# A change to a kernel

A Trainium2 kernel in raw Bass. Each change is traced through the code before it is run; then its result is given, and at the end why.

## The inputs

From the reference program:

~~~python
D_MODEL = 1024
BATCH = 1
SEQ = 512
DEPTH = 1
DEC_BATCH = 8
DEC_SEQ = 1
PAST_LEN = 4096
PAGE_SIZE = 128
HEAD_DIM = 64
W_MIX = D_MODEL
W_ATT = W_MIX // 2
W_MLSTM = W_MIX - W_ATT
H_ATT = W_ATT // HEAD_DIM
H_MLSTM = W_MLSTM // HEAD_DIM
DILATIONS = ((128, 1), (512, 4), (2048, 16))
MAX_WINDOW = 2048
ATT_BLOCK = 128
ROPE_THETA = 10000.0
CONV_W = 4
MLSTM_CHUNK = 64
PEER_HEADS = 8
PEER_NKEYS = 128
PEER_EXPERTS = PEER_NKEYS * PEER_NKEYS
PEER_DKEY = 256
PEER_TOPK = 16
PEER_BLOCK = 256
PROJ_SIZES = (W_ATT, W_ATT, W_ATT, 2 * W_MLSTM, W_MLSTM, 2 * H_MLSTM, W_MLSTM)
PROJ = sum(PROJ_SIZES)
EPS = 1e-6
NEG = -1e30
kernel_name = 'hymba_dilated_mlstm_peer_step'
_drawn_inputs = setup_inputs
def setup_inputs(seed: int = 0) -> dict:
    key = jax.random.key(seed)
    ks = jax.random.split(key, 24)
    f32 = jnp.float32
    def nrm(k, shape, scale):
        return scale * jax.random.normal(k, shape, f32)
    wb = min(MAX_WINDOW, PAST_LEN)
    forget_bias = jnp.linspace(3.0, 6.0, H_MLSTM, dtype=f32)
    b_gates = jnp.concatenate([nrm(ks[8], (DEPTH, H_MLSTM), 0.1),
                               forget_bias[None, :] + nrm(ks[9], (DEPTH, H_MLSTM), 0.1)], axis=-1)
    return {
        'x_prompt': nrm(ks[0], (BATCH, SEQ, D_MODEL), 1.0),
        'x_sample': nrm(ks[1], (DEC_BATCH, DEC_SEQ, D_MODEL), 1.0),
        'cache_attn_k': nrm(ks[2], (DEPTH, DEC_BATCH, wb, H_ATT, HEAD_DIM), 1.0),
        'cache_attn_v': nrm(ks[3], (DEPTH, DEC_BATCH, wb, H_ATT, HEAD_DIM), 1.0),
        'state_mlstm_C': nrm(ks[4], (DEPTH, DEC_BATCH, H_MLSTM, HEAD_DIM, HEAD_DIM), 0.1),
        'state_mlstm_n': nrm(ks[5], (DEPTH, DEC_BATCH, H_MLSTM, HEAD_DIM), 0.1),
        'state_mlstm_m': nrm(ks[6], (DEPTH, DEC_BATCH, H_MLSTM), 0.5),
        'state_mlstm_conv': nrm(ks[7], (DEPTH, DEC_BATCH, CONV_W - 1, 2 * W_MLSTM), 1.0),
        'norm1_g': 1.0 + nrm(ks[10], (DEPTH, D_MODEL), 0.02),
        'w_in': nrm(ks[11], (DEPTH, D_MODEL, PROJ), D_MODEL ** -0.5),
        'att_qnorm_g': 1.0 + nrm(ks[12], (DEPTH, HEAD_DIM), 0.02),
        'att_knorm_g': 1.0 + nrm(ks[13], (DEPTH, HEAD_DIM), 0.02),
        'b_gates': b_gates,
        'mlstm_conv_w': nrm(ks[14], (DEPTH, CONV_W, 2 * W_MLSTM), CONV_W ** -0.5),
        'mlstm_conv_b': nrm(ks[15], (DEPTH, 2 * W_MLSTM), 0.02),
        'mlstm_norm_g': 1.0 + nrm(ks[16], (DEPTH, W_MLSTM), 0.02),
        'w_out': nrm(ks[17], (DEPTH, W_MIX, D_MODEL), W_MIX ** -0.5),
        'norm2_g': 1.0 + nrm(ks[18], (DEPTH, D_MODEL), 0.02),
        'peer_w_query': nrm(ks[19], (DEPTH, D_MODEL, PEER_HEADS * PEER_DKEY), D_MODEL ** -0.5),
        'peer_qnorm_g': 1.0 + nrm(ks[20], (DEPTH, PEER_DKEY), 0.02),
        'peer_subkeys': nrm(ks[21], (DEPTH, PEER_HEADS, 2, PEER_NKEYS, PEER_DKEY // 2), (PEER_DKEY // 2) ** -0.5),
        'peer_u': nrm(ks[22], (DEPTH, PEER_EXPERTS, D_MODEL), D_MODEL ** -0.5),
        'peer_v': nrm(ks[23], (DEPTH, PEER_EXPERTS, D_MODEL), PEER_HEADS ** -0.5),
    }
def setup_inputs(seed=0):
    import zlib
    import numpy as np
    out = dict(_drawn_inputs(seed))
    spreads = {}
    factors = {'att_qnorm_g': 7.507,
     'att_knorm_g': 2.824,
     'mlstm_norm_g': 2.905,
     'norm2_g': 3.147,
     'peer_qnorm_g': 3.573}
    for name, (base, spread) in spreads.items():
        noise = np.random.default_rng([zlib.crc32(name.encode()), seed]).standard_normal(out[name].shape)
        drawn = base * np.exp(spread * noise) if base else spread * noise
        out[name] = jnp.asarray(drawn.astype(out[name].dtype))
    for name, factor in factors.items():
        out[name] = (out[name] * factor).astype(out[name].dtype)
    return out
~~~

## The kernel

This version passes the check below. Parts that the changes do not touch are left out, as marked.

~~~python
import math
import concourse.bass as bass
from concourse import mybir
F32 = mybir.dt.float32
BF16 = mybir.dt.bfloat16
U32 = mybir.dt.uint32
ALU = mybir.AluOpType
ACT = mybir.ActivationFunctionType
AX = mybir.AxisListType
P = 128
D = 1024
KT = D // P
SEQ = 512
DB = 8
NT = SEQ + DB
HALF = NT // 2
NPT = SEQ // P
NTT = NPT + 1
H = 8
DH = 64
WID = H * DH
CW = 4
TOPK = 16
NKEYS = 128
EPS = 1e-6
NEG = -1e30
LOWEST = -3.0e38
NCACHE = 2048
DIL = ((128, 1), (512, 4), (2048, 16))
GC = 4
# ... lines 31 to 37 stand in the diff
NQUADS = DENSE // 4
NPAIRS = NQUADS // 2
PRING = 4
RING = 5
NSC = 16
TROWS = 10
SSLOTS = DB * H * TOPK // P
XSLOTS = SSLOTS + EXTRA * H * TOPK // P
TSLOTS = XSLOTS + H * TOPK
BATCH = 4
# ... lines 48 to 55 stand in the diff
assert TILE_FIRST[NG] == TSLOTS and TSLOTS % BATCH == 0
WRING = 4
SEAM = NG - 2
EARLY_ROWS = 3
LAST_EVEN = (NG - 1) * GC - 1
UP_ROWS = 9
def paced(s):
    return max(0, KT * (NG - 2) * (s - UP_ROWS) // (TSLOTS - UP_ROWS) - 3)
COLT = 32
UPCOLS = (slice(0, DENSE), slice(DENSE, NT))
UPBANK = 512
ODD_ON_ACT = (1, 3, 7)
X_IN = (32, 16, 16, 16)
WARM = 10
AT_EXP = 21
AT_TABLES = 24
AT_GATES = 27
AT_WEIGH = 52
AT_EARLY = 55
# ... lines 75 to 104 left out
def psum_plan():
# ... lines 106 to 114 left out
    for n in range(0, len(att), 2):
        u += [("S", *at) for at in att[n + 2:n + 4]] + [("PT", *at) for at in att[n:n + 2]]
# ... lines 117 to 135 left out
    return {key: n for n, key in enumerate(u)}
def trunk_and_peer(nc, I, O):
# ... lines 138 to 164 left out
    def put(name, shape, dt, off):
        return nc.alloc_sbuf_tensor_at(name, shape, dt, offset=off)
    HT = KT * NT * 4
    a0 = base
    xT = put("xT", [P, KT, NT], F32, a0)
    hs0 = a0 + HT
    h_hi = put("h_hi", [P, KT, NT], BF16, hs0)
    h_lo = put("h_lo", [P, KT, NT], BF16, hs0 + HT // 2)
    ig, lf, fx, ax, lfm, cumB, nrow, mrow = [put(n, [H, NT], F32, hs0 + 2080 * k) for k, n in enumerate(
        ["ig", "lf", "fx", "ax", "lfm", "cumB", "nrow", "mrow"])]
    rates = put("rates", [H, GATED + SEQ], F32, hs0 + 2080 * 2)
    since, until = rates[:, 0:GATED], rates[:, GATED:GATED + SEQ]
    c0 = hs0 + HT
    tables = put("tables", [P, 4, GATED], BF16, c0)
    s_int = put("s_int", [DB * H, 3, TOPK], U32, c0 + 4160)
    s_lists = put("s_lists", [DB * H, 3, TOPK], F32, c0 + 4352)
    s_vrow, s_arow, s_gate = s_lists[:, 0, :].bitcast(U32), s_lists[:, 1, :].bitcast(U32), s_lists[:, 2, :]
    s_tmp = put("s_tmp", [DB * H, 2, TOPK], F32, c0 + 4672)
    s_who = put("s_who", [DB * H, 1], F32, c0 + 4800)
    s_junk = put("s_junk", [DB * H, DB], F32, c0 + 4864)
# ... lines 185 to 192 stand in the diff
    carried = put("carried", [P, H // 2, GATED], F32, c0)
    sSc = put("sSc", [P, 3, DB, H], F32, c0 + 6144)
    PTs = put("PTs", [P, 192], F32, c0 + 6912)
    dP = put("dP", [64, H], F32, c0 + 7680)
    Pd = put("Pd", [DB, H], F32, c0 + 7712)
    k0 = c0 + 4 * NT * 4
    const = put("const", [P, C_END], F32, k0)
    par = put("par", [P, P_END], F32, k0 + C_END * 4)
    s_acc = put("s_acc", [P, D], F32, k0 + 9216)
    ones = put("ones", [P, P], F32, k0 + (C_END + P_END + 1024) * 4)
    st = put("stats", [P, 384], F32, k0 + (C_END + P_END + 1024 + 128) * 4)
    e0 = k0 + (C_END + P_END + 1024 + 128 + 384) * 4
    token_eps, token_rms, token_eps1 = st[:, 328:333], st[:, 333:338], st[:, 338:343]
    final = st[:, 343:375]
    nv, na, ny = st[:, 192:232], st[:, 232:272], st[:, 272:312]
    ident = const[:, C_IDENT:C_IDENT + P]
    iota = const[:, C_IOTA:C_IOTA + P]
    column = const[:, C_COL:C_END].rearrange("p (b c) -> p b c", c=DB)
    maskt = const[:, C_MASK:C_MASK + SEQ]
    causal = const[:, C_CAUSAL:C_CAUSAL + P]
# ... lines 213 to 219 stand in the diff
    kT = put("kT", [P, 4, SEQ], F32, hs0)
    qrow = [put(f"qrow{b}", [P, WID], F32, hs0 + 8192 + 2048 * b) for b in range(3)]
    nM = [put(f"nM{h}", [P, SEQ], F32, B0 + 8320 + 2048 * h if h < 4 else hs0 + 2048 * (h - 4)) for h in range(H)]
    C0 = B0 + HT
    sqT = put("sqT", [P, KT, NT], F32, C0)
    mqkT = put("mqkT", [P, KT, NT], F32, C0)
    hraw = put("hraw", [P, NTT, WID], F32, C0)
    ht = put("ht", [P, WID], F32, C0 + 12288)
    SS = put("SS", [64, 385], F32, C0 + 14336)
    qg = [put(f"qg{b}", [P, 2, NT], F32, C0 + 4160 * b) for b in range(2)]
    qsq = [put(f"qsq{b}", [P, 2, NT], F32, C0 + 8320 + 4160 * b) for b in range(2)]
    kv = [put(f"kv{b}", [P, 3, WID], F32, C0 + 6144 * b) for b in range(2)]
    qks = [put("qks0", [DB, WID], F32, C0 + 12288)]
    D0 = C0 + HT
    qkT = put("qkT", [P, KT, NT], F32, D0)
    mixM = put("mixM", [P, 4, NT], F32, D0 + HT // 2)
    E0 = D0 + HT
    zq = put("zq", [P, NTT, WID], F32, E0)
    zk = put("zk", [P, NTT, WID], F32, E0 + 10240)
    qT = put("qT", [P, NPT, 4, P], F32, E0)
    mixA = put("mixA", [P, 4, NT], F32, B0)
    dtok = put("dtok", [DB, WID], F32, C0 + 14336)
    ktok = put("ktok", [P, NPT, WID], F32, E0 + 10240)
    dm = [put(f"dm{b}", [P, NPT, P], F32, at) for b, at in enumerate((C0 + 10240, E0 + 18432))]
    F0 = E0 + 20480
    zv = put("zv", [P, NTT, WID], F32, F0)
    Cst = put("Cst", [DH + 1, H, DH], F32, F0 + 4096)
    sgo = put("sgo", [P, NTT, WID], F32, F0 + 10240)
    skT = put("skT", [P, 2 * H, P], F32, F0 + 10240)
    mv1 = put("mv1", [P, NTT, H, DH + 1], F32, F0 + 20480)
    G0 = F0 + 20480 + 10400
# ... lines 251 to 257 left out
    msq, mtmp = [put(n, [P, NT], F32, G0 + 8192 + 2080 * k) for k, n in enumerate(["msq", "mtmp"])]
    Dd = [put(f"Dd{h}", [P, NPT, P], F32, (C0 if h < 4 else G0) + 2048 * (h % 4)) for h in range(H)]
    sdm = [put(f"sdm{b}", [P, NPT, P], F32, G0 + 8192 + 2048 * b) for b in range(4)]
    qs = [put(f"qs{b}", [P, GATED], F32, G0 + 16384 + 1536 * b) for b in range(2)]
    Cc = put("Cc", [P, NPT, H // 2, DH + 1], F32, E0)
# ... lines 263 to 270 left out
    kv.append(put("kv4", [P, 3, WID], F32, F0 + 14336))
# ... lines 272 to 276 left out
    assert X0 + 2048 <= nc.sbuf_usable_end, (X0 + 2048 - nc.sbuf_usable_end)
    vals = [put(f"vals{b}", [P, 2, TOPK], F32, E0 + 128 * b) for b in range(2)]
    ixs = [put(f"ixs{b}", [P, 2, TOPK], U32, E0 + 256 + 128 * b) for b in range(4)]
    CI = [put(f"CI{b}", [P, TOPK], U32, E0 + 768 + 64 * b) for b in range(2)]
    abu = put("abu", [P, 2, TOPK], U32, E0 + 896)
    abf = put("abf", [P, 2, TOPK], BF16, E0 + 1024)
    ranks16 = put("ranks16", [P, TOPK, TOPK], BF16, E0 + 1088)
    Ssb = [put(f"Ssb{b}", [P, 2, P], F32, G0 + 4096 + 1024 * b) for b in range(NSC)]
    msq2 = put("msq2", [P, NT], F32, E0 + 1600)
    msq8 = put("msq8", [1, DB, H], F32, E0 + 3712)
    hn = [put(f"hn{b}", [P, NT], F32, D0 + 8192 + 2080 * b) for b in range(4)]
    sq2T = put("sq2T", [P, KT, NT], F32, G0 + 3776)
    sq2sum = put("sq2sum", [P, NT], F32, E0 + 18048)
    qss = put("qss", [P, P], F32, E0 + 3968)
    rest = put("rest", [P, 2, P], F32, E0 + 4672)
    crest = put("crest", [P, TOPK * TOPK], F32, E0 + 5696)
    t_tmp = put("t_tmp", [P, 2, H * TOPK], F32, E0 + 5696)
    t_int = put("t_int", [P, 2, H * TOPK], U32, E0 + 6720)
    cand = put("cand", [P, TOPK, TOPK], F32, E0 + 6720)
    SC = put("SC", [P, NTT, P], F32, E0 + 7744)
    gt = put("gt", [P, NTT, P], F32, E0 + 10304)
    idx = put("idx", [P, NTT, 2, P], F32, E0 + 12864)
    M0 = F0 + 20480
    eq = [put(f"eq{b}", [P, 2, TOPK, TOPK], BF16, M0 + 1024 * b) for b in range(2)]
    ixf = put("ixf", [P, 2, TOPK], F32, M0 + 2048)
    picked = put("picked", [P, 2, TOPK, TOPK], F32, M0 + 2176)
    fold8 = put("fold8", [P, 2, 8, TOPK], F32, M0 + 4224)
    fold4 = put("fold4", [P, 2, 4, TOPK], F32, M0 + 5248)
    fold2 = put("fold2", [P, 2, 2, TOPK], F32, M0 + 5760)
    qz = put("qz", [P, 2, H, 64], F32, D0)
    qzsq = put("qzsq", [P, 2, 64], F32, D0 + 4096)
    u_raw = [put(f"u_raw{b}", [P, KT, GC * P], F32, W0 + 16384 * (1 - b)) for b in range(2)]
    u_hi = [put(f"u_hi{b}", [P, KT, GC * P], BF16, (F0, B0)[b]) for b in range(2)]
# ... lines 310 to 315 stand in the diff
    stage = [put(f"stage{b}", [P, NKEYS, TB], F32, T0 + 16384 * b) for b in range(2)]
    oneR = [put(f"oneR{b}", [P, 4, P, 2], BF16, T0 + 32768 + 2048 * b) for b in range(PRING)]
    assert T0 + 32768 + 2048 * PRING <= W0
    v_raw = [put(f"v_raw{b}", [P, GC, D], F32, (T0, W0 + 16384)[b]) for b in range(2)]
    v_hi = [put(f"v_hi{b}", [P, GC, D], BF16, (T0 + 16384, W0)[b]) for b in range(2)]
    v_lo = [put(f"v_lo{b}", [P, GC, D], BF16, (T0 + 24576, W0 + 8192)[b]) for b in range(2)]
    a_early = [put(f"a_early{b}", [P, GC, GATED], F32, T0 + 6144 * b) for b in range(2)]
    g_early = [put(f"g_early{b}", [P, NBLK, GC, TB], F32, T0 + 12288 + 6144 * b) for b in range(3)]
    w_early = [put(f"w_early{b}", [P, 2, GC, GATED], BF16, T0 + 12288 + 6144 * b) for b in range(3)]
    w_hl = [put(f"w_hl{b}", [P, 2, GC, GATED], BF16, at) for b, at in enumerate((E0 + 12288, F0, E0, E0 + 6144))]
    w_f = [put(f"w_f{b}", [P, GATED], F32, T0 + 38912 + 1536 * b) for b in range(2)]
    g_up = [put(f"g_up{b}", [P, NBLK, GC, TB], F32, E0 + 6144 * b) for b in range(2)]
    w_up = [put(f"w_up{b}", [P, 2, GC, GATED], BF16, (D0 + 1024, T0 + 32768)[b]) for b in range(2)]
    trow = [put(f"trow{b}", [P, D], F32, at) for b, at in enumerate(
        [c0, k0 + 1024, k0 + 5120, D0 + 8192, D0 + 12288] + [hs0 + 4096 * k for k in range(4)] + [C0])]
    t_acc = put("t_acc", [P, D], F32, B0 + 12288)
    x_acc = put("x_acc", [P, D], F32, B0)
    x_lists = put("x_lists", [P, 3, P], F32, T0 + 40960)
    x_vrow, x_arow, x_gate = x_lists[:, 0, :].bitcast(U32), x_lists[:, 1, :].bitcast(U32), x_lists[:, 2, :]
    assert T0 + 40960 + 1536 <= W0
    upair = [pa[:, 2 * b:2 * b + 2, :].rearrange("p f t -> p (f t)")[:, UPBANK - UPCOLS[0].stop:UPBANK + NT - UPCOLS[1].start]
             for b in range(2)]
    gbank = [pa[:, 4 + b, :] for b in range(4)]
    ybank = [pa[:, m, :] for m in range(KT)]
    d_qk = nc.dram_tensor("d_qk", (2, DB, WID), F32).ap()
    d_v = nc.dram_tensor("d_v", (DB, WID), F32).ap()
    d_q = nc.dram_tensor("d_q", (DB, WID), F32).ap()
    d_n = nc.dram_tensor("d_n", (H, SEQ), F32).ap()
    d_since = nc.dram_tensor("d_since", (H, GATED), F32).ap()
    d_g = nc.dram_tensor("d_g", (2, DB, H), F32).ap()
    d_new = nc.dram_tensor("d_new", (DB, H), F32).ap()
    d_h = nc.dram_tensor("d_h", (P, 32), F32).ap()
    d_gate = nc.dram_tensor("d_gate", (NBLK, P, NKEYS, TB), F32).ap()
    d_act = nc.dram_tensor("d_act", (NG, P, GC, GATED), F32).ap()
    d_w = nc.dram_tensor("d_w", (NG, P, 2 * GC * GATED), BF16).ap()
    d_acts = nc.dram_tensor("d_acts", (NKEYS * P * KEPT, 1), F32).ap()
    v_rows = I["v"].rearrange("g p (c d) -> (g p c) d", d=D)
    def sems(names):
        return [sem(n) for n in names.split()]
    x_in = [sem(f"x_in{k}") for k in range(KT // 2)]
    par_in, const_in, wg_in, cst_in = sems("par_in const_in wg_in cst_in")
    w_in = [sem(f"w_in{b}") for b in range(2)]
    kv_in = [sem(f"kv_in{b}") for b in range(5)]
    dve, act_o, pool_o = sems("dve_order act_order pool_order")
    ones_set, sq_done, h_done, head_squares, ax_done, ln_done, lf_done, m_done, enm_done = sems(
        "ones_set sq_done h_done head_squares ax_done ln_done lf_done m_done enm_done")
    conv_done, silu_done, kscaled, conv_out = sems("conv_done silu_done kscaled conv_out")
    rope_done, new_done, kp_out, vp_out, m_out = sems("rope_done new_done kp_out vp_out m_out")
    att_exp, att_inv, att_pv, att_out = sems(
        "att_exp att_inverse att_pv att_out")
    ml_diag, ml_exp, ml_wk, ml_norm = sems("ml_diag ml_exp ml_wk ml_norm")
    q_in = [sem(f"query_row_in{b}") for b in range(3)]
    n_in = [sem(f"row_maxima_in{half}") for half in range(2)]
    wa_made, wa_added = sems("attention_out_made attention_out_added")
    scr_g, scr_qk, scr_v = sems("scr_g scr_qk scr_v")
    sml_in, ss_in, h4_in, c_in = sems("sml_in ss_in h4_in c_in")
    k_used, s_neg, s_exp, s_prob, v_weighted, v_used = sems(
        "k_used s_neg s_exp s_prob v_weighted v_used")
    ms_ready, ms_exp, ms_made, ms_out, Cp_out = sems("ms_ready ms_exp ms_made ms_out Cp_out")
    sq2_done, h2_done, hn_done, hhi_done, hs_done, ms_rows = sems(
        "sq2_done h2_done hn_done hhi_done hs_done mean_square_rows")
    g_sub, g_exp, tb_done, tb_high = sems("g_sub g_exp tb_done tb_high")
    qz_zero, s_used, rank_steps, one_hot, looked = sems("qz_zero scores_used rank_steps one_hot_ranks looked_up")
    tb_made, tb_read, gl_one, gl_L, gl_mm, gl_ev = sems(
        "tb_made tb_read gl_one gl_L gl_mm gl_ev")
    g_stored, a_stored, as_stored = ([sem(f"{n}{b}") for b in range(2)] for n in ("g_stored", "a_stored", "as_stored"))
    u_in, v_in, early_in = ([sem(f"{n}{b}") for b in range(2)] for n in ("u_in", "v_in", "early_in"))
    early_steps, early_stored = sems("early_weighed_then_low early_stored")
    uhi_done, ulo_done, vhi_done, vlo_done = sems("uhi_done ulo_done vhi_done vlo_done")
    a_made, a_gelu, w_prod, whi_done, wlo_done, w_used, y_made, y_added = sems(
        "a_made a_gelu w_prod whi_done wlo_done w_used y_made y_added")
    s_steps, s_rows_set, s_moved, s_made, s_out = sems(
        "sample_steps sample_rows_set sample_lists_moved sample_made sample_out")
    t_weighed, t_added = sems("tile_weighed tile_added")
    gu_in, w_stored = ([sem(f"{n}{b}") for b in range(2)] for n in ("gates_up_in", "w_stored"))
    ww_in = [sem(f"w_in_again{b}") for b in range(WRING)]
    t_row_in = [sem(f"tile_row_in{b}") for b in range(TROWS)]
    t_dots_in = [sem(f"tile_dots_in{b}") for b in range(DOTS)]
# ... lines 394 to 400 stand in the diff
            self.eng, self.order, self.count = eng, order, {}
        def __call__(self, ins, signal=None):
            s = signal or self.order
            self.count[s.name] = self.count.get(s.name, 0) + 1
            ins.then_inc(s, 1)
            self.eng.wait_ge(s, self.count[s.name])
        def release(self, ins, key):
            release(ins, key)
            emptied(self.eng, key)
    ATT = [(i, h) for i in range(NPT) for h in range(H)]
    UNITS = [(h, i, P) for h in range(H) for i in range(NPT)] + [(H, NPT, DB * H)]
    TILE = [(P, H * TOPK)] * NPT + [(DB * H, TOPK)]
    LASTS = {"mqk0": ("mqk", 3, 1), "mqk1": ("mqk", 7, 1), "wo0": ("wo", 3, 1), "wo1": ("wo", 7, 1)}
    LASTS.update(q=("qk8",), k=("k", NPT - 1), v=("vm8",), mv=("mv", NPT - 1), mo=("mo", NPT - 1))
    LASTS.update({f"wq{g}": ("wq", 4 * g + 3, 1) for g in range(4)})
    def cache_slot(m):
        return (0, 1, 4)[m % 3] if m < DB else m % 4
    def cache_arrived(eng, m):
        loads = sum(cache_slot(n) == cache_slot(m) for n in range(m + 1))
# ... lines 420 to 426 left out
    with nc.allow_non_contiguous_dma(reason="a few hundred small elements of the decode batch"), block as blk:
        @blk.sync
        def _(sp):
# ... lines 430 to 435 left out
            def load_cache(m):
# ... lines 437 to 445 left out
                for g3, (_, dil) in enumerate(DIL):
# ... lines 447 to 472 left out
            sp.wait_ge(ms_made, 2)
            sp.dma_start(O["Cs"], Cs[:, :, :]).then_inc(ms_out, 16)
            sp.dma_start(O["ns"], sml[0:P:2, 256:320]).then_inc(ms_out, 16)
            sp.dma_start(O["ms"], sml[0:P:2, 320:321]).then_inc(ms_out, 16)
            for m in range(DB + 4, 2 * DB):
                load_cache(m)
            sp.wait_ge(v_used, DB)
            sp.wait_ge(n_in[0], 64)
            for n in range(7, len(WGROUPS)):
                load_weights(n)
                if n == 9:
                    sp.dma_start(skT[:, :, :], I["sk"]).then_inc(const_in, 16)
            def load_u(g):
                if g >= 2:
                    sp.wait_ge(ulo_done, 4 * (g - 1))
                sp.dma_start(u_raw[g % 2][:, :, :].rearrange("p k e -> p (k e)"), I["uT"][g]).then_inc(u_in[g % 2], 16)
            def store_activations(g):
                if g < SEAM:
                    sp.wait_ge(a_gelu, GC * (g + 1))
                else:
                    sp.wait_ge(a_gelu, kept_at(g, GC - 1))
                if g < EARLY:
                    sp.dma_start(d_act[g], act_f[g % 2][:, :, 0:GATED]).then_inc(a_stored[g % 2], 16)
                kept = d_acts[GC * P * KEPT * g:GC * P * KEPT * (g + 1), :].rearrange("(c p b) o -> p c (b o)", p=P, b=KEPT)
                sp.dma_start(kept, act_f[g % 2][:, :, DENSE:NT]).then_inc(as_stored[g % 2], 16)
            def load_gates_up(g):
                if g >= EARLY + 2:
                    sp.wait_ge(w_prod, GC * (g - EARLY - 1))
                sp.dma_start(g_up[g % 2][:, :, :, :], d_gate[:, :, GC * g:GC * (g + 1), :].rearrange(
                    "a p e t -> p a e t")).then_inc(gu_in[g % 2], 16)
            def store_w(g):
                sp.wait_ge(wlo_done, GC * (g - EARLY + 1))
                sp.dma_start(d_w[g], w_up[g % 2][:, :, :, :].rearrange("p x c t -> p (x c t)")
                             ).then_inc(w_stored[g % 2], 16)
            def store_gates(n):
                sp.wait_ge(gl_ev, min((n + 1) * QUADS, NQUADS))
                sp.dma_start(d_gate[n], stage[n % 2][:, :, :]).then_inc(g_stored[n % 2], 16)
            def load_v(j):
                if j >= 2:
                    sp.wait_ge(vlo_done, 4 * (j - 1))
                sp.dma_start(v_raw[j % 2][:, :, :].rearrange("p c d -> p (c d)"), I["v"][j]).then_inc(v_in[j % 2], 16)
            def load_early(e):
                if e >= 2:
                    sp.wait_ge(early_steps, 2 * (e - 1))
                if e >= 3:
                    sp.wait_ge(early_stored, 16 * (e - 2))
                sp.wait_ge(a_stored[e % 2], 16 * (e // 2 + 1))
                sp.dma_start(g_early[e % 3][:, :, :, :], d_gate[:, :, GC * e:GC * (e + 1), :].rearrange(
                    "a p e t -> p a e t")).then_inc(early_in[e % 2], 16)
                sp.dma_start(a_early[e % 2][:, :, :], d_act[e]).then_inc(early_in[e % 2], 16)
            def store_early(e):
                sp.wait_ge(early_steps, 2 * (e + 1))
                sp.dma_start(d_w[e], w_early[e % 3][:, :, :, :].rearrange("p x c t -> p (x c t)")
                             ).then_inc(early_stored, 16)
            def load_w(j):
                if j >= WRING:
                    sp.wait_ge(w_used, KT * (j - WRING + 1))
                if j >= EARLY:
                    sp.wait_ge(w_stored[j % 2], 16 * ((j - EARLY) // 2 + 1))
                sp.dma_start(w_hl[j % WRING][:, :, :, :].rearrange("p x c t -> p (x c t)"), d_w[j]
                             ).then_inc(ww_in[j % WRING], 16)
            arrived(sp, LASTS["wq2"])
            load_u(0)
            arrived(sp, LASTS["wq3"])
            load_u(1)
            for n in range(NKEYS):
                if n % GC == 1 and n // GC + 2 < NG:
                    load_u(n // GC + 2)
                if n % GC == GC - 1 and n // GC < SEAM:
                    store_activations(n // GC)
                if n in (SEAM * GC, SEAM * GC + 1):
                    store_activations(n - SEAM * GC + SEAM)
                for pair in gate_pairs_at(n):
                    if pair % (QUADS // 2) == QUADS // 2 - 1 or pair == NPAIRS - 1:
                        store_gates(pair // (QUADS // 2))
                if n == AT_WEIGH:
                    for b in range(2):
                        sp.wait_ge(g_stored[b], 16 * (NBLK // 2))
                    load_early(0)
                    load_gates_up(EARLY)
                    load_early(1)
                    load_gates_up(EARLY + 1)
                e = early_at(n, 3)
                if e is not None:
                    if e + 2 < EARLY:
                        load_early(e + 2)
                    store_early(e)
                if n == AT_V:
                    sp.wait_ge(early_stored, 16 * EARLY)
                    load_v(0)
                    load_w(0)
                if n % GC == 1 and n // GC + 1 >= EARLY + 2 and n // GC + 1 < NG:
                    load_gates_up(n // GC + 1)
                if n % GC == 2 and EARLY <= n // GC - 1 < SEAM:
                    store_w(n // GC - 1)
                if n == NKEYS - GC - 2:
                    sp.wait_ge(ulo_done, 4 * (NG - 1))
                    load_v(1)
            sp.wait_ge(a_made, made_at(NKEYS - 1))
            load_w(1)
            for j in range(2, NG):
# ... lines 574 to 582 left out
        def _(pool):
# ... lines 584 to 621 left out
            for half in range(2):
                for t in range(2):
                    pool.dma_start(sml[half:P:2, t * DH:(t + 1) * DH],
                                   d_qk[t].rearrange("b (h d) -> (b h) d", h=H)).then_inc(sml_in, 16)
                for t in range(2):
                    pool.dma_start(sml[half:P:2, 160 + t:161 + t],
# ... lines 628 to 691 left out
            pool.memset(qss[:, :], 0.0)
            pool.memset(qz[:, :, :, :], 0.0).then_inc(qz_zero, 1)
            for s, v in ((m_out, 16), (vp_out, VP_OUT), (kp_out, KP_OUT), (Cp_out, CP_OUT), (ms_out, MS_OUT)):
                pool.wait_ge(s, v)
            for u, (h, i, r) in enumerate(UNITS):
                P4 = lambda x: x.then_inc(pool_o, 1)
                pool.wait_ge(one_hot, u + 1)
                P4(pool.tensor_copy(ixf[0:r, :, :], ixs[u % 4][0:r, :, :]))
                pool.wait_ge(pool_o, SQUARES + 5 * u + 1)
                P4(pool.tensor_tensor(picked[0:r], eq[u % 2][0:r], ixf[0:r, :, :].unsqueeze(3).to_broadcast(
                    [r, 2, TOPK, TOPK]), ALU.mult))
                for n, (src, dst) in enumerate(((picked, fold8), (fold8, fold4), (fold4, fold2))):
                    w = 8 >> n
                    pool.wait_ge(pool_o, SQUARES + 5 * u + 2 + n)
                    P4(pool.tensor_tensor(dst[0:r], src[0:r, :, 0:w, :], src[0:r, :, w:2 * w, :], ALU.add))
                pool.wait_ge(pool_o, SQUARES + 5 * u + 5)
                pool.tensor_tensor(idx[0:r, i, :, (h % H) * TOPK:(h % H + 1) * TOPK], fold2[0:r, :, 0, :],
                                   fold2[0:r, :, 1, :], ALU.add).then_inc(looked, 1)
                pool.wait_ge(looked, u + 1)
# ... lines 711 to 722 stand in the diff
                    pool.wait_ge(t_weighed, b - DOTS + 1)
                pool.indirect_dma_start(t_dots[:, s:s + 1], None, d_acts, bass.IndirectOffsetOnAxis(
                    ap=t_arow[:, s:s + 1], axis=0)).then_inc(t_dots_in[b % DOTS], 16)
            def slot_row(s):
                if s >= TROWS:
                    pool.wait_ge(t_added, s - TROWS + 1)
                pool.indirect_dma_start(trow[s % TROWS][:, :], None, v_rows, bass.IndirectOffsetOnAxis(
                    ap=t_vrow[:, s:s + 1], axis=0)).then_inc(t_row_in[s % TROWS], 16)
            pool.wait_ge(s_moved, MOVED)
            pool.wait_ge(a_gelu, kept_at(SEAM, 0))
            for s in range(EARLY_ROWS):
                slot_row(s)
            for b in range(2):
                pool.wait_ge(as_stored[b], 16 * (NG // 2))
                pool.wait_ge(a_stored[b], 16 * (EARLY // 2))
            for s in range(LEAD + EARLY_ROWS):
                slot_dot(s)
            pool.wait_ge(a_gelu, made_at(LAST_EVEN))
            slot_row(EARLY_ROWS)
# ... lines 742 to 748 left out
            for s in range(UP_ROWS, TSLOTS):
# ... lines 750 to 752 left out
                if s + LEAD < TSLOTS:
                    slot_dot(s + LEAD)
        @blk.scalar
        def _(act):
# ... lines 757 to 805 left out
            for n, key in enumerate((("sq",), ("sk",))):
# ... lines 807 to 841 left out
            for n, (i, h) in enumerate(ATT):
# ... lines 843 to 906 left out
            def gelu(n):
                g, c = n // GC, n % GC
                act.wait_ge(a_made, made_at(n))
                if c == 0 and g >= 2:
                    if g - 2 < EARLY:
                        act.wait_ge(a_stored[g % 2], 16 * (g // 2))
# ... lines 913 to 915 left out
                cols = slice(0, NT if g < SEAM else DENSE)
                A(act_f[g % 2][:, c, cols], upair[n % 2][:, cols], ACT.Gelu).then_inc(a_gelu, 1)
            def gelu_kept(g):
                act.wait_ge(w_prod, GC * (g - 1 - EARLY))
                act.wait_ge(as_stored[g % 2], 16 * (g // 2))
                for c in range(GC):
                    act.wait_ge(a_made, kept_at(g, c))
                    A(act_f[g % 2][:, c, DENSE:NT], gbank[c][:, 0:KEPT], ACT.Gelu).then_inc(a_gelu, 1)
            def evacuate(q):
                n = q // QUADS
                if q % QUADS == 0 and n >= 2:
                    act.wait_ge(g_stored[n % 2], 16 * (n // 2))
                act.wait_ge(gl_mm, q + 1)
                at = 4 * (q % QUADS)
                A(stage[n % 2][:, :, at:at + 4], gbank[q % 4].rearrange("p (t e) -> p e t", t=4), ACT.Copy
# ... lines 931 to 937 left out
            def w_high_up(i):
# ... lines 939 to 942 left out
                A(w_up[g % 2][:, 0, c, :], w_f[i % 2][:, :], ACT.Copy).then_inc(whi_done, 1)
            def weighed_high(e):
                act.wait_ge(early_steps, 2 * e + 1)
                A(w_early[e % 3][:, 0, :, :], a_early[e % 2][:, :, :], ACT.Copy).then_inc(act_o, 1)
# ... lines 947 to 966 left out
            for n in range(NKEYS):
# ... lines 968 to 970 left out
                if n % GC == GC - 1 and n // GC + 2 < NG:
# ... lines 972 to 988 left out
            act.wait_ge(ulo_done, 4 * NG)
            for j in range(1, NG):
                v_high(j)
        @blk.vector
        def _(v):
# ... lines 994 to 1030 left out
            for n, dst in enumerate((ig, fx)):
                for f in range(2):
                    at = COLT * (2 * n + f)
                    t = slice(f * HALF, (f + 1) * HALF)
                    ins = tt(dst[:, t], bk[at:at + H, 0:HALF], rstd[at:at + H, t], ALU.mult)
# ... lines 1036 to 1193 left out
            for n, (i, h) in enumerate(ATT):
# ... lines 1195 to 1234 left out
            def heads_out(pair):
# ... lines 1236 to 1243 left out
                for x, h in enumerate(hs):
# ... lines 1245 to 1323 left out
            at = {}
            def step(name, ins):
                at[name] = len(at) + 1
                ins.then_inc(rank_steps, 1)
            def after(name):
                v.wait_ge(rank_steps, at[name])
# ... lines 1330 to 1471 left out
            for i in range(NTT):
                r, n = TILE[i]
                after(("total", i))
                step(("share", i), v.reciprocal(nv[0:r, i * H:i * H + n // TOPK], nv[0:r, i * H:i * H + n // TOPK]))
            for i in range(NTT):
                after(("share", i))
# ... lines 1478 to 1489 left out
            sdo(v.tensor_copy(t_gate[:, XSLOTS:TSLOTS], gt[:, NPT - 1, :]))
            sdo(v.tensor_tensor_reduce(t_tmp[:, 1, :], ident, iota, 1.0, float(EXTRA), ALU.mult, ALU.add, t_who[:, :]))
            sdo(ts(t_tmp[:, 0, :], second, float(KEPT), t_who[:, :], ALU.mult, ALU.add))
            sdo(stt(t_arow[:, XSLOTS:TSLOTS], first, float(KEPT * P), t_tmp[:, 0, :], ALU.mult, ALU.add))
# ... lines 1494 to 1499 left out
            sdo(stt(t_vrow[:, XSLOTS:TSLOTS], second, float(GC), t_tmp[:, 0, :], ALU.mult, ALU.add))
# ... lines 1501 to 1503 left out
            sdo(ts(t_who[tail, :], t_who[tail, :], -float(P), None, ALU.add))
            sdo(ts(t_tmp[tail, 0, :], second, float(KEPT), t_who[tail, :], ALU.mult, ALU.add))
# ... lines 1506 to 1513 left out
            sdo(v.tensor_reduce(xsel[:, :], ident.rearrange("p (h t) -> p t h", t=EXTRA), AX.X, ALU.add))
# ... lines 1515 to 1517 left out
            sdo(ts(s_who[:, :], s_who[:, :], float(EXTRA + P), None, ALU.add))
# ... lines 1519 to 1527 left out
            sdo(v.tensor_copy(seld2[0:n64, :], seld))
            sdo(v.tensor_copy(t_gate[0:n64, 0:SSLOTS], s_gate[:, 0:SSLOTS]))
            sdo(v.tensor_copy(t_arow[0:n64, 0:SSLOTS], s_arow[:, 0:SSLOTS]))
            sdo(v.tensor_copy(t_vrow[0:n64, 0:SSLOTS], s_vrow[:, 0:SSLOTS]), s_rows_set)
# ... lines 1532 to 1546 left out
                    "p (q t) -> p q t", q=4).unsqueeze(2).to_broadcast([P, 4, P, 2])
                tt(oneL[u % 2][:, :, :, :], keys, each(0), ALU.is_equal).then_inc(gl_one, 1)
                if u >= PRING:
                    v.wait_ge(gl_mm, 2 * (u - PRING + 1))
                tt(oneR[u % PRING][:, :, :, :], keys, each(1), ALU.is_equal)
                v.wait_ge(gl_one, u + 1)
                for part in range(2):
                    tt(gateL[u % PRING][:, part, :, :, :], oneL[u % 2][:, :, :, :], each(2 + part), ALU.mult
                       ).then_inc(gl_L, 1)
            def v_low(g, s):
                v.wait_ge(vhi_done, g * GC + s + 1)
                if g >= 2 and s == 0:
                    v.wait_ge(w_used, KT * (g - 1))
                tt(v_lo[g % 2][:, s, :], v_raw[g % 2][:, s, :], v_hi[g % 2][:, s, :], ALU.subtract).then_inc(vlo_done, 1)
            def weigh_up(i):
                g, c = EARLY + i // GC, i % GC
                v.wait_ge(a_gelu, made_at(EARLY * GC + i))
                if c == 0:
                    v.wait_ge(gu_in[g % 2], 16 * ((g - EARLY) // 2 + 1))
                if i >= 2:
                    v.wait_ge(wlo_done, i - 1)
                tt(w_f[i % 2][:, :].rearrange("p (a t) -> p a t", a=NBLK),
                   act_f[g % 2][:, c, 0:GATED].rearrange("p (a t) -> p a t", a=NBLK), g_up[g % 2][:, :, c, :],
                   ALU.mult).then_inc(w_prod, 1)
            def w_low_up(i):
                g, c = EARLY + i // GC, i % GC
                v.wait_ge(whi_done, i + 1)
                tt(w_up[g % 2][:, 1, c, :], w_f[i % 2][:, :], w_up[g % 2][:, 0, c, :], ALU.subtract).then_inc(wlo_done, 1)
            def weigh_early(e):
                v.wait_ge(early_in[e % 2], 32 * (e // 2 + 1))
                split = lambda x: x.rearrange("p c (a t) -> p c a t", a=NBLK)
                tt(split(a_early[e % 2][:, :, :]), split(a_early[e % 2][:, :, :]),
                   g_early[e % 3][:, :, :, :].rearrange("p a c t -> p c a t"), ALU.mult).then_inc(early_steps, 1)
            def early_rest(e):
                v.wait_ge(act_o, len(ODD_ON_ACT) + 2 + e + 1)
                tt(w_early[e % 3][:, 1, :, :], a_early[e % 2][:, :, :], w_early[e % 3][:, 0, :, :], ALU.subtract
                   ).then_inc(early_steps, 1)
            def slot_row(s):
                if s % BATCH == 0:
                    b = s // BATCH
                    v.wait_ge(t_dots_in[b % DOTS], 16 * BATCH * (b // DOTS + 1))
                    if s == 0:
                        v.wait_ge(s_moved, MOVED)
                    sdo(tt(t_wts[:, s:s + BATCH], t_dots[:, s:s + BATCH], t_gate[:, s:s + BATCH], ALU.mult), t_weighed)
                v.wait_ge(t_row_in[s % TROWS], 16 * (s // TROWS + 1))
                acc = s_acc if s < SSLOTS else x_acc if s < XSLOTS else t_acc
                if s in (0, SSLOTS, XSLOTS):
# ... lines 1594 to 1601 left out
            for n in range(6 * GC, NKEYS):
                if n // GC + 1 < NG - 1:
                    u_low(n // GC + 1, n % GC)
                if n == SEAM * GC:
                    for s in range(4):
                        u_low(NG - 1, s)
# ... lines 1608 to 1610 left out
                if i == 1:
                    v.wait_ge(s_moved, MOVED)
# ... lines 1613 to 1630 left out
            for j in range(2, NG):
# ... lines 1632 to 1642 left out
        def _(pe):
            def product(dst, pairs, key=None, each=None):
                for n, (l, r) in enumerate(pairs):
# ... lines 1646 to 1657 left out
            def gates(k):
                pe.wait_ge(h_done, k + 1)
                for n in range(2):
                    for f in range(2):
                        at = COLT * (2 * n + f)
                        mm = pe.matmul(bk[at:at + H, 0:HALF], wg[:, k, n * H:(n + 1) * H], hT[:, k, halves[f]],
# ... lines 1664 to 1686 left out
            for n, src in enumerate((msq, rstd)):
# ... lines 1688 to 1694 left out
            def sample_pair(key, first, second):
                wa, wb = weights_arrived(pe, first), weights_arrived(pe, second)
                bk = claim(pe, key)
                for k in range(KT):
                    for at, w in ((0, wa), (COLT, wb)):
                        mm = pe.matmul(bk[at:at + DB, :], hT[:, k, SEQ:NT], w[:, k, :],
# ... lines 1701 to 1711 left out
            for n, key in enumerate((("sq",), ("sk",))):
# ... lines 1713 to 1718 left out
            for x, src in enumerate((arow, enm, until)):
# ... lines 1720 to 1763 left out
            def values(n):
                (i, h), at = ATT[n], slice(ATT[n][1] // 2 * P, (ATT[n][1] // 2 + 1) * P)
# ... lines 1766 to 1769 left out
                for j in range(i + 1):
                    for x in range(2):
                        mm = pe.matmul(acc[i % 2][DH * x:DH * (x + 1), at], zv[:, j, (h + x) * DH:(h + x + 1) * DH],
# ... lines 1773 to 1793 left out
            for n, (i, h) in enumerate(ATT):
# ... lines 1795 to 1833 left out
            def numerators(pair):
# ... lines 1835 to 1841 left out
                for i in range(NPT):
                    out = slice(i * (DH + 1), (i + 1) * (DH + 1))
                    for x, h in enumerate(hs):
                        mm = pe.matmul(bks[x][:, out], sdm[h % 4][:, i, :], mv1[:, i, h, :], start=True, stop=(i == 0))
                    for x, h in enumerate(hs):
# ... lines 1847 to 1945 left out
            def up(n):
# ... lines 1947 to 1951 left out
                for k in range(KT):
                    for x, (w, hs) in enumerate(((u_hi, h_hi), (u_hi, h_lo), (u_lo, h_hi))):
# ... lines 1954 to 1959 left out
            def up_kept(g):
                pe.wait_ge(ulo_done, g * 4 + 4)
                pe.wait_ge(gl_ev, NQUADS)
                for c in range(GC):
                    if g > SEAM:
                        pe.wait_ge(a_gelu, kept_at(SEAM, c))
                    for k in range(KT):
                        for x, (w, hs) in enumerate(((u_hi, h_hi), (u_hi, h_lo), (u_lo, h_hi))):
# ... lines 1968 to 1970 left out
            def transposed_tables():
                pe.wait_ge(looked, len(UNITS))
                for i in range(NPT - 1):
                    pe.wait_ge(tb_done, i + 1)
                    for x, src in enumerate((idx[:, i, 0, :], idx[:, i, 1, :], gt[:, i, :])):
# ... lines 1976 to 2008 left out
            for g in range(NG):
                pe.wait_ge(vlo_done, g * GC + GC)
                if g < SEAM:
                    pe.wait_ge(ww_in[g % WRING], 16 * (g // WRING + 1))
                    wt = w_hl[g % WRING]
                else:
                    pe.wait_ge(wlo_done, LATE_KEYS)
                    wt = w_up[g % 2]
                for m in ((4, 5, 6, 7, 0, 1, 2, 3) if g == 0 else range(KT)):
                    if g == 0 and m in (0, 2):
                        pe.wait_ge(a_gelu, made_at(NKEYS - 2 + m // 2))
                    for c in range(GC):
                        for x, (w, z) in enumerate(((v_hi, 0), (v_hi, 1), (v_lo, 0))):
                            mm = pe.matmul(ybank[m][:, 0:DENSE], w[g % 2][:, c, m * P:(m + 1) * P], wt[:, z, c, 0:DENSE],
                                           start=(g == 0 and c == 0 and x == 0),
                                           stop=(g == NG - 1 and c == GC - 1 and x == 2))
                    if g == NG - 1:
                        pe.wait_ge(t_added, TSLOTS)
                        product(ybank[m][:, DENSE:GATED], [(x_acc[:, m * P:(m + 1) * P], xsel[:, :])])
                        turn(ybank[m][:, GATED:SEQ], t_acc[:, m * P:(m + 1) * P], P).then_inc(y_made, 1)
                    else:
                        mm.then_inc(w_used, 1)
                    if g == NG - 1 and m == 3:
                        pe.wait_ge(y_added, 1)
                        for k in range(KT):
                            mm = product(ybank[0][:, k * DB:(k + 1) * DB], [(s_acc[:, k * P:(k + 1) * P], seld2[:, :])])
                        mm.then_inc(s_made, 1)
def constants():
# ... lines 2037 to 2049 left out
    for at, fn in ((C_COS, np.cos), (C_SIN, np.sin)):
        t = fn(ang.astype(np.float64)).astype(np.float32).reshape(NTT, P, 32)
        c[:, at:at + 160] = t.transpose(1, 0, 2).reshape(P, 160)
# ... lines 2053 to 2059 left out
def kernel(x_prompt, x_sample, cache_attn_k, cache_attn_v, state_mlstm_C, state_mlstm_n, state_mlstm_m,
# ... lines 2061 to 2072 left out
    at = dict(q=0, k=WID, v=2 * WID, mqk0=3 * WID, mqk1=4 * WID, mv=5 * WID, mo=6 * WID + 16)
    wo, wq = np.asarray(w_out)[0], np.asarray(peer_w_query)[0]
    groups = []
    for g in WGROUPS:
        if g in at:
            groups.append(w[:, at[g]:at[g] + 512])
# ... lines 2079 to 2095 left out
    ins = dict(
# ... lines 2097 to 2105 left out
        uT=A(np.asarray(peer_u)[0].reshape(NG, GC * P, KT, P).transpose(0, 3, 2, 1).reshape(NG, P, KT * GC * P)),
        v=A(np.asarray(peer_v)[0].reshape(NG, GC, P, D).transpose(0, 2, 1, 3).reshape(NG, P, GC * D)),
# ... lines 2108 to 2115 left out
    I = {n: nc.dram_tensor(f"in_{n}", a.shape, mb.dt.from_np(a.dtype), kind="ExternalInput").ap() for n, a in ins.items()}
    O = {n: nc.dram_tensor(f"out_{n}", s, F32, kind="ExternalOutput").ap() for n, s in outs.items()}
# ... lines 2118 to 2130 left out
~~~

## The check

Each version is built for the chip and then run in the instruction-level simulator with its race detector on. The run must end, and the outputs must be finite and agree with the reference within bounds. A version can fail by a data race, a semaphore race, a deadlock, NaN or inf, wrong values, a read of memory that it has not written, or a refusal by the build. The simulator fills memory that was never written with NaN and refuses most reads of bytes that still belong to an earlier tile. The race detector takes semaphore waits and drains, with what follows from them, as order. Queue order serves between TensorE's matmuls and transposes, except in the row-tile case below; on another engine it does not order a compute instruction's write after an earlier compute instruction's read, whatever the distance. It also counts as data races, when nothing orders them, two engines on one PSUM bank and 32-partition quadrant, reads included; two matmuls from different row tiles of one tiling mode into one bank and quadrant; and two Pool instructions in which different Q7 cores both read or both write the same 16 partitions, the cores being counted from each operand's start partition. A wait on an engine's compute instruction covers its earlier compute instructions. Most reads of SBUF or PSUM bytes last written under another tensor's name are refused, padding included.

## Change 1, to the kernel above

~~~diff
--- before.py
+++ after.py
@@ -31,7 +31,7 @@
 NG = NKEYS // GC
 TB = 32
 GATED = SEQ - P
-EXTRA = 16
+EXTRA = 32
 DENSE = GATED - EXTRA
 NBLK = GATED // TB
 QUADS = TB // 4
@@ -48,8 +48,8 @@
 LEAD = 6
 DOTS = 4
 KEPT = EXTRA + P + DB
-HALVES = P // (EXTRA * H)
-assert HALVES * EXTRA * H == P
+SHARES = P // EXTRA
+assert SHARES * EXTRA == P
 EARLY = 14
 LATE_KEYS = (NG - EARLY) * GC
 TILE_FIRST = [max(0, j - 1) * TSLOTS // (NG - 1) for j in range(NG + 1)]
@@ -185,8 +185,6 @@
     t_lists = put("t_lists", [P, 3, TSLOTS], F32, c0 + 4928)
     t_vrow, t_arow, t_gate = t_lists[:, 0, :].bitcast(U32), t_lists[:, 1, :].bitcast(U32), t_lists[:, 2, :]
     t_dots, t_wts = [put(n, [P, TSLOTS], F32, c0 + 4928 + 4 * TSLOTS * (3 + k)) for k, n in enumerate(["t_dots", "t_wts"])]
-    t_who = put("t_who", [P, 1], F32, c0 + 4928 + 20 * TSLOTS)
-    xsel = put("xsel", [P, EXTRA], F32, c0 + 8064)
     ones_row = put("ones_row", [H, SEQ], F32, c0)
     arow = put("arow", [H, SEQ], F32, c0 + 2048)
     enm = put("enm", [H, SEQ], F32, c0 + 4096)
@@ -213,7 +211,6 @@
     cosT = const[:, C_COS:C_SIN].rearrange("p (i r) -> p i r", r=32)
     sinT = const[:, C_SIN:C_SEL].rearrange("p (i r) -> p i r", r=32)
     seld = const[0:64, C_SEL:C_SELH]
-    seld2 = put("seld2", [P, DB], F32, c0 + 8000)
     selh = const[0:64, C_SELH:C_COL]
     B0 = e0
     hT = put("hT", [P, KT, NT], F32, B0)
@@ -310,6 +307,9 @@
     u_lo = [put(f"u_lo{b}", [P, KT, GC * P], BF16, (D0 + 8192, B0 + 8192)[b]) for b in range(2)]
     act_f = [put(f"act_f{b}", [P, GC, NT], F32, C0 + 8320 * b) for b in range(2)]
     keys2 = put("keys2", [P, P, 2], BF16, D0)
+    xsel = put("xsel", [P, EXTRA], F32, D0 + 512)
+    seld2 = put("seld2", [P, DB], F32, D0 + 640)
+    t_who = put("t_who", [P, 1], F32, D0 + 672)
     gateL = [put(f"gateL{b}", [P, 2, 4, P, 2], BF16, E0 + 4096 * b) for b in range(PRING)]
     oneL = [put(f"oneL{b}", [P, 4, P, 2], BF16, E0 + 16384 + 2048 * b) for b in range(2)]
     T0 = F0 + 8192
@@ -394,7 +394,7 @@
     y_out = sem("y_out")
     GAINS = NPT
     SQUARES = GAINS + KT - 1
-    MOVED = (2 + HALVES * H) * 16
+    MOVED = (2 + SHARES) * 16
     CONV_OUT, KP_OUT, VP_OUT, MS_OUT, CP_OUT, SML_IN = 3 * 16, (NPT + 1) * 16, (NPT + 1) * 16, 3 * 16, 2 * 16, 9 * 16
     class Ordered:
         def __init__(self, eng, order):
@@ -711,12 +711,10 @@
             pool.wait_ge(s_rows_set, 1)
             pool.dma_start(t_lists[DB * H:P, :, 0:SSLOTS], s_lists[:, :, SSLOTS:TOPK]).then_inc(s_moved, 16)
             pool.dma_start(seld2[DB * H:P, :], seld).then_inc(s_moved, 16)
-            for half in range(HALVES):
-                for h in range(H):
-                    at = EXTRA * (H * half + h)
-                    pool.dma_start(t_lists[at:at + EXTRA, :, SSLOTS:XSLOTS],
-                                   x_lists[P - EXTRA:P, :, h * TOPK + half * (XSLOTS - SSLOTS):][:, :, 0:XSLOTS - SSLOTS]
-                                   ).then_inc(s_moved, 16)
+            for share in range(SHARES):
+                at, n = EXTRA * share, XSLOTS - SSLOTS
+                pool.dma_start(t_lists[at:at + EXTRA, :, SSLOTS:XSLOTS], x_lists[P - EXTRA:P, :, n * share:n * share + n]
+                               ).then_inc(s_moved, 16)
             def slot_dot(s):
                 b = s // BATCH
                 if s % BATCH == 0 and b >= DOTS:
~~~

### Trace

**Step 1. The diff, hunk by hunk.**
- `EXTRA` 16 → 32. This alters `DENSE`, `UPCOLS`, `KEPT`, `XSLOTS`, `TSLOTS`, `TILE_FIRST`, `paced`, and the shapes of `d_acts`, `t_lists`, `t_dots`, `t_wts`, `xsel`.
- `HALVES` becomes `SHARES = P // EXTRA`, with a new assert.
- `t_who`, `xsel` and `seld2` leave the c0 area. They go to D0+672, D0+512 and D0+640, after `keys2`.
- `MOVED` becomes `(2 + SHARES) * 16`.
- The Pool copies from `x_lists` to `t_lists` become 4 DMAs of 32 partitions.

**Step 2. Constants.** GATED = 384, DENSE = 352, KEPT = 32+128+8 = 168. SSLOTS = 8, XSLOTS = 8 + 32·128/128 = 40, TSLOTS = 168. Asserts: 4·32 = 128; TILE_FIRST[32] = 31·168//31 = 168; 168 % 4 = 0. All hold.

**Step 3. Does the c0 area hold the longer lists?** `t_lists` runs from 4928 for 3·168·4 = 2016 bytes, to 6944. `t_dots` takes 6944 to 7616 and `t_wts` 7616 to 8288. The area ends at k0 = c0 + 4·520·4 = c0+8320, leaving 32 bytes. The old places of `seld2` (8000) and `xsel` (8064) would lie inside `t_wts`, but both have moved. The lists start after `s_junk`, which ends at 4896. `sSc`, `PTs`, `dP` and `Pd` lie beneath them, but they belong to the decode attention, and the lists are filled by vector ops and DMAs under their own names.

**Step 4. Does the D0 gap hold the moved tensors?** `keys2` is 128·2·2 = 512 bytes, D0 to 512. `xsel` is 128 bytes, to 640. `seld2` is 32 bytes, to 672. `t_who` ends at 676. `w_up[0]` starts at D0+1024 and `u_lo[0]` at D0+8192; `trow[3]` and `trow[4]` are at D0+8192 and D0+12288. No late tensor in print covers 512 to 676.

**Step 5. Could the new writes race with `qz`?** `qz` covers D0 to 4096, so the new names lie over its head 2. Pool writes zeros there before `qz_zero`, and scoring uses it for the decode rows. `t_who` is first written after the `("share", i)` steps of all five tiles, the decode tile included. Those shares need the decode scores, made from `qz`, so its readers are behind a chain of waits. The fill and read lines of `qz` are left out, and so is the exact chain. `seld2` rows 64 to 127 are written by a Pool DMA after `pool.wait_ge(s_rows_set, 1)`, whose increment sits on a vector op still later. All columns of `xsel` and all 128 rows of `seld2` are written before use (`tensor_reduce(xsel[:, :])`; vector 0:64, DMA 64:128).

**Step 6. Are the shares complete and correctly placed?** n = 32. Share 0 copies `x_lists[96:128, :, 0:32]` to partitions 0 to 31, slots 8 to 39. Share 2 copies columns 64:96 to partitions 64 to 95. Share 3 copies 96:128 to partitions 96 to 127. Each of the 128 choices of each of 32 tokens is moved once. Partition p holds token p % 32. `xsel` reduces `ident` viewed as "p (h t) -> p t h" with t = 32, giving 1 where p % 32 = t. The two agree. The DMA steps partitions only through dim 0, as the Trainium skill's DMA page requires.

**Step 7. Semaphore `s_moved`.** The increments are one `t_lists` DMA, one `seld2` DMA and 4 shares: 6·16 = 96 = MOVED. Vector waits for it before `t_weighed` at slot 0 and at `i == 1`. The latter matters: `w_f[1]` (T0+40448 to 41984) overlaps `x_lists` (T0+40960 onwards). The full total means all six have landed, so no partial count can satisfy the wait.

**Step 8. Row indices.** `t_who` is p + EXTRA = p + 32, which is the column of token 384+p in the kept block, since 384 − 352 = 32. For `tail`, −128 gives p − 96, which is 0..31 for tokens 352..383 on partitions 96..127. The decode rows add EXTRA + P = 160, and 160+7 = 167 < 168. The factors use KEPT. The definition of `tail` is left out; the new range starts at partition 96, a quadrant boundary.

**Step 9. PSUM.** `upair` is the flat range 512−352 = 160 to 512+168 = 680. Columns 0:352 fill bank 0's 160..511, and 352:520 go to bank 1's 0..167. No piece crosses a bank. `gbank[c][:, 0:168]` fits in a bank. At the end `ybank[m][:, 352:384]` takes a product of width 32, which matches `xsel`, and it comes after the last dense matmul of that bank. Even if its start flag clears the written-bits there, the data of 0:352 stay.

**Step 10. Are columns 352:384 of `act_f` ready for `weigh_up`?** For g below SEAM = 30, gelu writes all 520 columns. For 30 and 31 the kept part comes from `gelu_kept`, and `weigh_up` still reads 0:384. It did so for 368:384 before. The relevant order of act's calls is left out. The wider range uses the same instructions and waits, and the product uses only `wt[..., 0:DENSE]`, so the surplus weights never enter a result.

**Step 11. Can pacing deadlock?** `paced(s)` = 240(s−9)//159 − 3. Rows 9 and 10 give 0. s = 100 gives 137−3 = 134, so PE must be in group 16; vector's interval there is j = 19. s = 167 gives 238−3 = 235, group 29, at j = 31. The total `w_used` is 248. The demand stays behind the interval, if `v_low` keeps about pace with j; that loop is left out. `TILE_FIRST[2]` goes from 4 to 5 and `TILE_FIRST[3]` from 9 to 10, so row 4 and row 9 may each be taken one interval sooner. Row 4 uses `trow[4]` over `u_lo[0]`, like row 3, and row 9 lies on C0. Their Pool waits are partly left out; no printed line makes them depend on a later vector step.

**Step 12. Accumulators.** `x_acc` still starts at slot 8 over `u_hi[1]`, unchanged. `t_acc` starts at 40 instead of 24, so later. PE waits `t_added` ≥ 168, which the rows up to TILE_FIRST[32] supply. Dot batches: 42, each waiting 64 per turn on its semaphore, and `b // DOTS + 1` matches.

**Step 13. Weighing.** Sizes, indices, counts and the copies agree. The riskiest new access is vector's write of `t_who` and `xsel` over old `qz` bytes, closed by `after(("share", i))` following the decode scores. Second is the shift of rows 4 and 9 against unseen waits. The forecast is a pass, with a deadlock or a race over D0 as the remaining risks.

Verdict before the run: it passes the check (chance of passing: 80 in 100).

### Result

The version deadlocked.

~~~text
DeadlockException: Deadlock detected!
simulate(): machine quiescent with 43 timeline(s) still parked — deadlock:
  core 0 I-1489: parked on SemWait { wait: SyncWait { sync_type: semaphore, id: 219, ant_name: Some("a_gelu"), wait_mode: sem_ge_imm, wait_value: Some(121), wait_reg: None }, receive_overhead_ns: 8 }
  core 0 I-15081: parked on SemWait { wait: SyncWait { sync_type: semaphore, id: 219, ant_name: Some("a_gelu"), wait_mode: sem_ge_imm, wait_value: Some(57), wait_reg: None }, receive_overhead_ns: 29 }
~~~

## Trying a fix

The printed message is cut: only two of 43 parked timelines show, both waiting on `a_gelu`, for 121 and 57. Neither shows the origin. `EXTRA = 32` makes `DENSE` 352, `NQUADS` 88 and `NPAIRS` 44. The last pair, 43, ends a full block, so both halves of sync's test name the same call, `store_gates(10)`. With 46 pairs, pair 45 stored block 11. Now `g_stored[1]` gets blocks 1, 3, 5, 7 and 9, 80 in all, while sync at `AT_WEIGH` waits for 16·(12//2) = 96. No early or upward loads follow; the activations likely stall through unprinted waits. As long as the `GATED` readers still load twelve blocks, a repair must store block 11 too. Lowering the wait would leave `d_gate[11]` unwritten; `stage[1]` holds finite block 9 values for its unused columns.

~~~diff
--- before.py
+++ after.py
@@ -544,6 +544,8 @@
                     store_activations(n - SEAM * GC + SEAM)
                 for pair in gate_pairs_at(n):
-                    if pair % (QUADS // 2) == QUADS // 2 - 1 or pair == NPAIRS - 1:
+                    if pair % (QUADS // 2) == QUADS // 2 - 1:
                         store_gates(pair // (QUADS // 2))
+                    if pair == NPAIRS - 1:
+                        store_gates(NBLK - 1)
                 if n == AT_WEIGH:
                     for b in range(2):
~~~

Pair 43 now stores blocks 10 and 11, so both `g_stored` semaphores reach 96. Block 11's store waits for `gl_ev` 88; no evacuation overwrites `stage[1]` afterwards, and blocks 9 and 11 only read it. The added increment follows every earlier wait on that semaphore. Its values reach weight columns 352 to 383 alone, which the product omits. Hidden waits around rows 4 and 9, or a race over D0, could still show; a pass is more likely than not. Chance of passing: 71 in 100.

The patched version passed the check.

The run confirms that the twelfth store ends the deadlock, with no other fault in the simulator; it does not test the guess about stalled activations, and the patched version was not run on a chip. That stall need not come from unprinted waits: without `load_early`, `weigh_early` waits on `early_in` and `weighed_high` on `early_steps`, though where these calls stand among the gelu calls is left out. The body of `gate_pairs_at` is left out too; the pass shows that pair 43 comes up no later than `AT_WEIGH`. The patch cures the fault but stores, reloads and weighs a stale copy of block 9 for unused columns. It supplies just one missing block: `EXTRA = 64` would pass the `SHARES` assert and leave block 10 unstored.

## Why change 1 failed

A wait for at least a count needs at least that many increments, and here `GATED` sets the wait while `DENSE` sets the stores. The shortfall follows from the code's arithmetic. At `EXTRA = 16` a partial last block made the twelfth store and so protected these lines. A chip would hang too: the Trainium skill's page on debugging hangs lists unsatisfiable semaphore waits as a cause.

The trace in hindsight. Step 2 worked out the constants but not `NBLK`, `NQUADS` or `NPAIRS`, and step 1 left `NQUADS` and `NPAIRS` out of what `EXTRA` alters. No step visited `store_gates` or the `AT_WEIGH` wait, though all those lines were printed.

Step 10 treated columns 352 to 383 as harmless surplus because the product uses only `wt[..., 0:DENSE]`. It checked `act_f` but not the other operand: `g_up` and `g_early` load block 11 of `d_gate`, which the changed version never writes. In the patched version that block is written, with finite values, so the surplus is harmless there.

Step 11 asked about deadlock only through `paced` and the row slots, and the hang lay in a wait it did not list. Step 13's statement that the counts agree is false: the count of gate stores does not agree with the wait for them. The deadlock it named as a risk did occur, but not for the reasons it weighed; the patched version passed with the D0 placement and the shifted rows as the change left them.

To carry over. When a constant changes a loop's trip count, recount the increments each semaphore of the loop receives and compare them with every wait target, above all one derived from a different constant. Check especially whether a special case for a partial last block has merged with a full one.
